# A change to a kernel

A Trainium2 kernel in raw Bass. Each change is traced through the code before it is run; then its result is given, and at the end why.

## The inputs

From the reference program:

~~~python
D_MODEL = 1024
BATCH = 1
SEQ = 512
DEPTH = 1
DEC_BATCH = 1
DEC_SEQ = 64
PAST_LEN = 1024
CHUNK = 64
N_META = 16
POOL_W = D_MODEL // 2
POOL_WINDOWS = (2, 4, 8, 16)
N_POOL_GROUPS = len(POOL_WINDOWS)
POOL_GC = POOL_W // N_POOL_GROUPS
POOL_STATE = max(POOL_WINDOWS) - 1
SB_HEADS = 8
SB_HEAD_DIM = 64
ATTN_W = SB_HEADS * SB_HEAD_DIM
QBLOCK = 128
D_FF = 4 * D_MODEL
IN_W = POOL_W + 3 * ATTN_W + 2 * D_MODEL
LN_EPS = 1e-5
ALPHA = (2.0 * DEPTH) ** 0.25
BETA_INIT = (8.0 * DEPTH) ** -0.25
SB_SCALE = SB_HEAD_DIM ** -0.5
kernel_name = "hybrid_pool_stickbreak_streaming_step"
_drawn_inputs = setup_inputs
def setup_inputs(seed: int = 0) -> dict:
    key = jax.random.key(seed)
    ks = jax.random.split(key, 24)
    def nrm(k, shape, scale):
        return jax.random.normal(k, shape, jnp.float32) * scale
    return {
        "x_prompt": nrm(ks[0], (BATCH, SEQ, D_MODEL), 1.0),
        "x_sample": nrm(ks[1], (DEC_BATCH, DEC_SEQ, D_MODEL), 1.0),
        "cache_k": nrm(ks[2], (DEPTH, DEC_BATCH, PAST_LEN, SB_HEADS, SB_HEAD_DIM), 1.0),
        "cache_v": nrm(ks[3], (DEPTH, DEC_BATCH, PAST_LEN, SB_HEADS, SB_HEAD_DIM), 1.0),
        "state_pool": nrm(ks[4], (DEPTH, DEC_BATCH, POOL_STATE, POOL_W), 1.0),
        "meta": nrm(ks[5], (N_META, D_MODEL), 1.0),
        "ln_in_g": 1.0 + nrm(ks[6], (D_MODEL,), 0.05),
        "ln_in_b": nrm(ks[7], (D_MODEL,), 0.02),
        "w_in": nrm(ks[8], (DEPTH, D_MODEL, IN_W), D_MODEL ** -0.5),
        "b_in": nrm(ks[9], (DEPTH, IN_W), 0.02),
        "w_pool_grp": nrm(ks[10], (DEPTH, N_POOL_GROUPS, POOL_GC, POOL_GC), POOL_GC ** -0.5),
        "pool_scale": 1.0 + nrm(ks[11], (DEPTH, POOL_W), 0.1),
        "w_br_pool": nrm(ks[12], (DEPTH, POOL_W, D_MODEL), POOL_W ** -0.5 * BETA_INIT),
        "w_br_attn": nrm(ks[13], (DEPTH, ATTN_W, D_MODEL), ATTN_W ** -0.5 * BETA_INIT),
        "w_out": nrm(ks[14], (DEPTH, D_MODEL, D_MODEL), D_MODEL ** -0.5 * BETA_INIT),
        "b_out": nrm(ks[15], (DEPTH, D_MODEL), 0.02),
        "ln1_g": 1.0 + nrm(ks[16], (DEPTH, D_MODEL), 0.05),
        "ln1_b": nrm(ks[17], (DEPTH, D_MODEL), 0.02),
        "w_mlp1": nrm(ks[18], (DEPTH, D_MODEL, D_FF), D_MODEL ** -0.5 * BETA_INIT),
        "b_mlp1": nrm(ks[19], (DEPTH, D_FF), 0.02),
        "w_mlp2": nrm(ks[20], (DEPTH, D_FF, D_MODEL), D_FF ** -0.5 * BETA_INIT),
        "b_mlp2": nrm(ks[21], (DEPTH, D_MODEL), 0.02),
        "ln2_g": 1.0 + nrm(ks[22], (DEPTH, D_MODEL), 0.05),
        "ln2_b": nrm(ks[23], (DEPTH, D_MODEL), 0.02),
    }
def setup_inputs(seed=0):
    import zlib
    import numpy as np
    out = dict(_drawn_inputs(seed))
    spreads = {}
    factors = {'cache_k': 8.0,
     'cache_v': 3.957,
     'state_pool': 4.142,
     'ln_in_b': 2.737,
     'pool_scale': 3.919,
     'b_out': 3.435,
     'ln1_b': 2.84,
     'b_mlp1': 6.828,
     'b_mlp2': 3.356,
     'ln2_b': 2.912}
    for name, (base, spread) in spreads.items():
        noise = np.random.default_rng([zlib.crc32(name.encode()), seed]).standard_normal(out[name].shape)
        drawn = base * np.exp(spread * noise) if base else spread * noise
        out[name] = __import__('jax').numpy.asarray(drawn.astype(out[name].dtype))
    for name, factor in factors.items():
        out[name] = (out[name] * factor).astype(out[name].dtype)
    return out
~~~

## The kernel

This version passes the check below. Parts that the changes do not touch are left out, as marked.

~~~python
from contextlib import ExitStack
import concourse.bass as bass
from concourse import mybir
F32 = mybir.dt.float32
F32R = mybir.dt.float32r
BF16 = mybir.dt.bfloat16
ALU = mybir.AluOpType
ACT = mybir.ActivationFunctionType
P = 128
D_MODEL, META, SEQ, DEC, PAST = 1024, 16, 512, 64, 1024
HEADS, HD = 8, 64
ATTN_W, POOL_W, D_FF = HEADS * HD, 512, 4096
POOL_WINDOWS = (2, 4, 8, 16)
STATE = max(POOL_WINDOWS) - 1
T = META + SEQ + DEC
TA = SEQ + DEC
HT, HA = T // 2, TA // 2
KC = D_MODEL // P
PAIRS = HEADS // 2
ALPHA = 2.0 ** 0.25
SB_SCALE = HD ** -0.5
LN_EPS = 1e-5
NEG = -1.0e30
BANK = 512
# ... lines 25 to 29 left out
RAW, SPLIT = 4, 2
# ... lines 31 to 36 left out
GROUPS, OPS = 4, 7
# ... lines 38 to 54 left out
V_BIN, V_PSCALE, V_BOUT = 0, 32, 36
V_LNIN_G, V_LNIN_B, V_LN1_G, V_LN1_B, V_LN2_G, V_LN2_B = 44, 52, 60, 68, 76, 84
V_B1, V_B2, V_COUNT = 92, 124, 132
C_U, C_Q, C_K, C_GATE = 0, 4, 8, 16
# ... lines 59 to 93 left out
LAG = 4
# ... lines 95 to 102 left out
def encoder_step(nc, x, wstream, w2_d, vecs_d, bv_d, kc_d, vc_d, state_d, wpool_d, y_out, k_out, v_out, s_out):
    with ExitStack() as ctx:
        base = 16512
        def sb(name, shape, dt, at):
            return nc.alloc_sbuf_tensor_at(name, [P] + shape, dt, offset=base + 4 * at)
        def sem(name):
            return ctx.enter_context(nc.semaphore(name))
# ... lines 110 to 126 left out
        wpool = sb("wpool", [4, P], F32, 19232)
        A0 = 19744
        kcache = sb("kcache", [PAIRS, PAST], F32, A0)
        vcache = sb("vcache", [8, ATTN_W], F32, A0 + 4096)
# ... lines 131 to 143 left out
        inv_d = sb("inv_d", [P], F32, A0 + 32832)
# ... lines 145 to 163 left out
        stay_hi = [sb(f"stay_hi{i}", [2, UNIT], F32R, A0 + at) for i, at in enumerate((4608, 9216, 18432))]
        stay_lo = [sb(f"stay_lo{i}", [2, UNIT], F32R, A0 + at + 2 * UNIT) for i, at in enumerate((4608, 9216, 18432))]
        r1 = sb("r1", [KC, TA], F32, A0)
        sum1, sumsq1, var1, rstd1, mean1 = (
            sb(name, [TA], F32, A0 + 27968 + i * TA)
            for i, name in enumerate(("sum1", "sumsq1", "var1", "rstd1", "mean1")))
# ... lines 170 to 175 left out
        sum2, sumsq2, var2, rstd2, mean2 = (
            sb(name, [TA], F32, A0 + 23040 + i * TA)
            for i, name in enumerate(("sum2", "sumsq2", "var2", "rstd2", "mean2")))
        sq2 = sb("sq2", [2, TA], F32, A0 + 23040 + 5 * TA)
        first_r2 = sb("first_r2", [TA], F32R, A0 + 23040 + 7 * TA)
        k2_hi = sb("k2_hi", [UNIT], F32R, A0 + 16192)
        k2_lo = sb("k2_lo", [UNIT], F32R, A0 + 17216)
# ... lines 183 to 193 stand in the diff
        lin = ctx.enter_context(nc.psum_tensor("lin", [P, 2, BANK], F32))
        small = ctx.enter_context(nc.psum_tensor("small", [P, BANK], F32))
        zf = z[:, :, :].rearrange("p b n -> p (b n)")
        vecs_in, bv_in, wpool_in = sem("vecs_in"), sem("bv_in"), sem("wpool_in")
        kc_in, vc_in, state_in = sem("kc_in"), sem("vc_in"), sem("state_in")
        x_in = [[sem(f"x_in{h}_{k}") for k in range(KC // 2)] for h in range(2)]
        unit_in = [sem(f"unit_in{s}") for s in range(RAW)]
        hi_split, lo_split = sem("hi_split"), sem("lo_split")
        half_done, unit_done = sem("half_done"), sem("unit_done")
        bank_free = [sem("bank_free0"), sem("bank_free1")]
        made, consts = sem("made"), sem("consts")
        q_zero, bq8_done = sem("q_zero"), sem("bq8_done")
        v_ready, k_stored, v_stored, s_stored, y_stored = (
            sem("v_ready"), sem("k_stored"), sem("v_stored"), sem("s_stored"), sem("y_stored"))
        qk_done, abs_done, expn_done, ln_done, sp_done = (
            sem("qk_done"), sem("abs_done"), sem("expn_done"), sem("ln_done"), sem("sp_done"))
        sphi_done, splo_done, run_done, tri_done, w_done, pv_done = (
            sem("sphi_done"), sem("splo_done"), sem("run_done"), sem("tri_done"), sem("w_done"), sem("pv_done"))
        attn_hi_done, attn_lo_done = sem("attn_hi_done"), sem("attn_lo_done")
        win_done, ust_done, pooled = sem("win_done"), sem("ust_done"), sem("pooled")
        pool_mm, pool_scaled, pool_hi_done, pool_lo_done = (
# ... lines 215 to 224 stand in the diff
            sem("n1_prep1"), sem("n1_prep"), sem("n1_first"), sem("n1_shift"), sem("n1_d0"))
        n1_sq, n1_sum, n1_sumsq, n1_terms = sem("n1_sq"), sem("n1_sum"), sem("n1_sumsq"), sem("n1_terms")
        n1_msq, n1_mean, n1_var, n1_guess, n1_rstd = (
            sem("n1_msq"), sem("n1_mean"), sem("n1_var"), sem("n1_guess"), sem("n1_rstd"))
        n1_centred_v, n1_centred_g, n1_scaled, n1_hi, n1_lo = (
            sem("n1_centred_v"), sem("n1_centred_g"), sem("n1_scaled"), sem("n1_hi"), sem("n1_lo"))
        ones_made = sem("ones_made")
        r2_based, b2_made = sem("r2_based"), sem("b2_made")
        set_in = [[sem(f"set_in{e}_{i}") for i in range(4)] for e in range(2)]
        s_made, s_hi, s_lo, op_done, r_added = (
            sem("s_made"), sem("s_hi"), sem("s_lo"), sem("op_done"), sem("r_added"))
        t_made, ones_2_made = sem("t_made"), sem("ones_2_made")
        n2_first, n2_shift, n2_d0, n2_terms = sem("n2_first"), sem("n2_shift"), sem("n2_d0"), sem("n2_terms")
        n2_sq, n2_sum, n2_sumsq = ([sem(f"{n}{h}") for h in range(2)] for n in ("n2_sq", "n2_sum", "n2_sumsq"))
        n2_msq, n2_mean, n2_var, n2_guess, n2_rstd = (
            sem("n2_msq"), sem("n2_mean"), sem("n2_var"), sem("n2_guess"), sem("n2_rstd"))
        n2_centred_v, n2_centred_g, n2_scaled, n2_out = (
            sem("n2_centred_v"), sem("n2_centred_g"), sem("n2_scaled"), sem("n2_out"))
        f_hi_done, f_sq_done, f_lo_done = sem("f_hi_done"), sem("f_sq_done"), sem("f_lo_done")
        class Norm:
            def __init__(self, name, width, r_at, tmp_at, g, b, col, direct, by_dve, sq_slots=2):
# ... lines 246 to 257 left out
                self.s = {s: sem(f"{name}_{s}") for s in names}
# ... lines 259 to 269 left out
                return z[:, 2, 0:self.hw] if h == 0 else small[:, 0:self.hw]
            def mean_bank(self, h):
                return z[:, h, 0:self.hw]
            def sq_bank(self, h):
                return xo[:, h, 0:self.hw]
# ... lines 275 to 281 stand in the diff
            if m < 2:
                return whi[:, m, :], wlo[:, m, :]
            return (k2_hi[:, :], k2_lo[:, :]) if m == 2 else (k3_hi[:, :], k3_lo[:, :])
        def r0_mean(h):
# ... lines 286 to 295 stand in the diff
        def f_op(o, i, part):
            return f_ops[:, PAIR_AT[i], o, part, :]
        def op_home(o):
            if o % 3 == 0:
                return third_hi[:, :], third_lo[:, :]
# ... lines 301 to 358 left out
        def v_bank(t):
            return xo[:, t, :] if t < 2 else lin[:, t - 2, :] if t < 4 else small[:, :]
        @block.sync
        def _(sp):
            def load_unit(q4, j, first=False):
                if not first:
                    sp.wait_ge(lo_split, (q4 - 1) * RAW + j + 1)
                sp.dma_start(raw[:, j, :], wstream[q4 * RAW + j]).then_inc(unit_in[j], 16)
            for h in range(2):
# ... lines 368 to 382 stand in the diff
            def load_set(s, g, i):
                sp.dma_start(w_set[g % 2][:, i, :], w2_d[s, g, i]).then_inc(set_in[g % 2][i], 16)
            for s in range(2):
                end = U_MLP1[s] + PASS_UNITS[s]
                for i, u in ((AL, end - 4), (DE, end - 3), (BE, end - 2), (GA, end - 2)):
                    sp.wait_ge(lo_split, u + 1)
                    load_set(s, 0, i)
                sp.wait_ge(f_lo_done, F_TILES * (s + 1))
                for i in (BE, AL, DE, GA):
                    load_set(s, 1, i)
                for g in range(2, GROUPS):
                    o = OPS * (GROUPS * s + g - 2)
                    sp.wait_ge(s_made, 4 * (GROUPS * s + g - 2) + 4)
                    load_set(s, g, BE)
                    sp.wait_ge(s_lo, o + 5)
                    load_set(s, g, AL)
                    sp.wait_ge(s_lo, o + 6)
                    load_set(s, g, DE)
                    sp.wait_ge(s_lo, o + 7)
                    load_set(s, g, GA)
                sp.wait_ge(s_lo, OPS * (GROUPS * s + 3))
                for j in range(RAW):
                    load_unit((U_MLP1[s + 1]) // RAW, j, first=True)
                with sp.Fori(U_MLP1[s + 1] // RAW + 1, (U_MLP1[s + 1] + PASS_UNITS[s + 1]) // RAW + 2 * s) as q4:
                    for j in range(RAW):
                        load_unit(q4, j)
            for h in range(2):
                for k in range(KC):
                    sp.wait_ge(n2_out, KC * h + k + 1)
                    sp.dma_start(y_out[:, k, half(h)], r2[:, k, half(h)]).then_inc(y_stored, 16)
            sp.wait_ge(y_stored, 2 * 16 * KC)
            sp.wait_ge(k_stored, 16)
            sp.wait_ge(v_stored, 32)
            sp.wait_ge(s_stored, 16)
        @block.tensor
        def _(pe):
            def split_ready(q4, j):
                pe.wait_ge(lo_split, 4 * q4 + j + 1)
# ... lines 421 to 444 left out
            def linear_pair(u, n, hi, lo, col, hw, chunk_ready=None, between=None):
# ... lines 446 to 448 left out
                for h in range(2):
# ... lines 450 to 456 left out
                    for e, k in steps:
# ... lines 458 to 462 left out
                        if chunk_ready is not None and e == 0:
# ... lines 464 to 467 left out
                        if (h, e, k) == (1, 0, 2) and between is not None:
                            between()
            def norm_shift(ln, h):
                pe.matmul(ln.shift_bank(h), inv_d[:, :], ln.r[:, 0, ln.cols(h)], start=True, stop=True)\
                    .then_inc(ln.s["shift_mm"], 1)
            def norm_sums(ln, h):
                c = ln.cols(h)
                if ln.direct:
                    pe.wait_ge(ln.s["sum"], ln.direct - 1)
                    pe.matmul(ln.mean_bank(h), inv_d[:, :], ln.sum[:, 0, c], start=True, stop=False)
                    pe.wait_ge(ln.s["sumsq"], ln.direct - 1)
                    pe.matmul(ln.sq_bank(h), inv_d[:, :], ln.sumsq[:, 0, c], start=True, stop=False)
                for i, k in enumerate(range(ln.direct, KC)):
                    pe.wait_ge(*ln.d_ready(h, i))
                    pe.matmul(ln.mean_bank(h), inv_d[:, :], ln.r[:, k, c], start=(k == 0), stop=(k == KC - 1))
# ... lines 483 to 511 stand in the diff
                        if k == 0:
                            pe.wait_ge(lo_split, m0 + 1)
                            if 2 * h + m0 // 2:
                                pe.wait_ge(bank_free[0], N_K + 2 * h + m0 // 2)
                        pe.wait_ge(n0_lo, KC * h + k + 1)
                        last = keys_half(m0, h, k)
                        if k == KC - 1:
                            last.then_inc(done, 1)
                    if k >= LAG:
                        if k == LAG:
                            pe.wait_ge(lo_split, m0 + 2)
# ... lines 523 to 532 stand in the diff
            for m in range(4):
                linear(1, m, N_Q + m, h_hi, h_lo, META, HA)
            def values():
                for j in range(4):
                    split_ready(2, j)
# ... lines 538 to 548 left out
            def linear_half(u, h):
                if u < U_GATE:
                    n, col, hw = N_U + u - U_U, 0, HT
# ... lines 552 to 562 left out
            def scores(i):
                if i == 0:
                    pe.wait_ge(kc_in, 16)
                    pe.wait_ge(made, 11)
# ... lines 567 to 628 left out
            def weighted_values(i):
                pe.wait_ge(w_done, 2 * i + 1)
                if i < 3:
                    if i == 0:
                        pe.wait_ge(vc_in, 16)
# ... lines 634 to 821 left out
            def end_half(m, h):
                home = end_home(m)
                bank, before = out_bank(m, h)
                if h == 0:
                    pe.wait_ge(lo_split, U_MLP2 + m + 1)
# ... lines 827 to 853 left out
        def _(act):
            def apart():
                act.wait_ge(consts, 1)
            def split(q4, j):
# ... lines 858 to 860 left out
                nc.scalar.activation(whi[:, j % SPLIT, :], raw[:, j, :], ACT.Copy).then_inc(hi_split, 1)
            def split_kept(u, home, free):
                act.wait_ge(unit_in[u % RAW], 16 * (u // RAW + 1))
                act.wait_ge(unit_done, free)
                nc.scalar.activation(home[0], raw[:, u % RAW, :], ACT.Copy).then_inc(hi_split, 1)
            def split_next(q4, j):
                split(q4 + (j + 1) // 4, (j + 1) % 4)
            def split_end(m):
                u = U_MLP2 + m
                act.wait_ge(unit_in[u % RAW], 16 * (u // RAW + 1))
                act.wait_ge(unit_done, U_MLP2 + (-1, 0, 0, 0, 1, 2, 0, 0)[m])
                nc.scalar.activation(end_home(m)[0], raw[:, u % RAW, :], ACT.Copy).then_inc(hi_split, 1)
# ... lines 873 to 883 left out
            def square_half(ln, k, h):
# ... lines 885 to 887 left out
                nc.scalar.activation(ln.sq[:, k % 2, ln.cols(h)], ln.r[:, k, ln.cols(h)], ACT.Square)\
                    .then_inc(ln.s["half_sq"], 1)
            def mean_out(ln, h):
                act.wait_ge(*ln.count("terms", h, ln.terms))
                nc.scalar.activation(ln.var[:, 0, ln.cols(h)], ln.mean_bank(h), ACT.Square)\
                    .then_inc(ln.s["msq"], 1)
                nc.scalar.activation(ln.mean[:, 0, ln.cols(h)], ln.mean_bank(h), ACT.Copy)\
                    .then_inc(ln.s["mean"], 1)
            def root(ln, h):
# ... lines 897 to 899 left out
                nc.scalar.activation(rstd, ln.var[:, 0, c], ACT.Ln).then_inc(ln.s["guess"], 1)
# ... lines 901 to 903 left out
                nc.scalar.activation(ln.sumsq[:, 0, c], rstd, ACT.Square).then_inc(ln.s["guess"], 1)
            def norm_hi(ln, k, h):
                act.wait_ge(*ln.count("scaled", h, k + 1))
                c = ln.cols(h)
                out = h_hi[:, k, ln.col + c.start:ln.col + c.stop]
# ... lines 909 to 931 stand in the diff
                nc.scalar.activation(guess0[:, c], rstd0[:, c], ACT.Square).then_inc(n0_guess, 1)
            def norm0_hi(k, h):
                act.wait_ge(n0_scaled, KC * h + k + 1)
                nc.scalar.activation(h_hi[:, k, half0(h)], r0[:, k, half0(h)], ACT.Identity, bias=vec(V_LNIN_B + k))\
                    .then_inc(n0_hi, 1)
            def split_keys(m):
                act.wait_ge(unit_in[m], 16)
                nc.scalar.activation(key_home(m)[0], raw[:, m, :], ACT.Copy).then_inc(hi_split, 1)
            def key_out(m, h):
                if h:
                    act.wait_ge(unit_done, U_K + m + 1)
                else:
# ... lines 944 to 977 stand in the diff
            norm0_hi(2, 1)
            norm0_hi(3, 1)
            key_out(3, 0)
            for k in range(4, KC):
                norm0_hi(k, 1)
# ... lines 983 to 985 left out
            nc.scalar.activation(whi[:, 0, :], raw[:, 0, :], ACT.Copy).then_inc(hi_split, 1)
# ... lines 987 to 989 left out
            for m in range(4):
                split_next(1, m)
                act.wait_ge(half_done, N_Q + m + 1)
                nc.scalar.activation(q_t[:, m, 0:HA], lin[:, 0, 0:HA], ACT.Identity, bias=bq8[:, m:m + 1],
                                     scale=SB_SCALE).then_inc(bank_free[0], 1)
            act.wait_ge(made, 7)
            nc.scalar.activation(tri_r[:, :], tri[:, :], ACT.Copy)
            nc.scalar.activation(below_r[:, :], below[:, :], ACT.Copy).then_inc(consts, 1)
# ... lines 998 to 1008 left out
            def logarithm(i, p):
# ... lines 1010 to 1012 left out
                nc.scalar.activation(at, at, ACT.Ln, bias=1.0).then_inc(ln_done, 1)
# ... lines 1014 to 1021 left out
            def pool_output_hi():
                act.wait_ge(pool_scaled, 5)
                act.wait_ge(k_stored, 16)
                nc.scalar.activation(pool_hi[:, :, 0:SEQ], u_t[:, :, META:UP], ACT.Copy).then_inc(pool_hi_done, 1)
                nc.scalar.activation(pool_hi[:, :, SEQ:TA], u_t[:, :, UP + STATE:UT], ACT.Copy)\
                    .then_inc(pool_hi_done, 1)
            def sums_hi(i):
                for p, (a, b) in enumerate(pieces(i)):
# ... lines 1030 to 1038 left out
                    nc.scalar.activation(out, src, ACT.Copy).then_inc(sphi_done, 1)
# ... lines 1040 to 1049 left out
            def head_out_hi(i):
# ... lines 1051 to 1053 left out
                if i == 2:
                    for e in range(2):
                        rows = slice(64 * e, 64 * e + 64)
                        src = small[rows, :].rearrange("p (c n) -> p c n", c=PAIRS)[:, :, 64 * e:64 * e + 64]
                        nc.scalar.activation(attn_hi[rows, :, SEQ:TA], src, ACT.Copy).then_inc(attn_hi_done, 1)
                else:
                    nc.scalar.activation(attn_hi[:, (i - 3) // 2, 0:SEQ], pair_out, ACT.Copy).then_inc(attn_hi_done, 1)
            def after_half(u, h):
                if h:
                    split((u + 2) // 4, (u + 2) % 4)
                elif u < U_GATE:
                    m = u - U_U
                    act.wait_ge(half_done, N_U + m + 1)
                    nc.scalar.activation(u_t[:, m, 0:HT], lin[:, 0, 0:HT], ACT.Identity,
                                         bias=vec(V_BIN + C_U + m)).then_inc(bank_free[0], 1)
                else:
                    m = u - U_GATE
                    act.wait_ge(half_done, N_GATE + m + 1)
                    nc.scalar.activation(gates[:, m // KC, m % KC, 0:HA], lin[:, 0, 0:HA], ACT.Identity,
                                         bias=vec(V_BIN + C_GATE + m)).then_inc(bank_free[0], 1)
# ... lines 1074 to 1114 left out
            def residual_hi(m):
                act.wait_ge(bank_free[0], N_BR + m + 1)
                act.wait_ge(bank_free[1], N_BR + m + 1)
                nc.scalar.activation(r1[:, m, :], h_hi[:, m, META:T].bitcast(F32), ACT.Identity,
                                     bias=vec(V_BOUT + m), scale=ALPHA).then_inc(n1_prep1, 1)
# ... lines 1120 to 1163 left out
            def norm1_hi(k, h):
                act.wait_ge(n1_scaled, KC * h + k + 1)
                nc.scalar.activation(h_hi[:, k, META + h * HA:META + (h + 1) * HA], r1[:, k, half(h)], ACT.Identity,
                                     bias=vec(V_LN1_B + k)).then_inc(n1_hi, 1)
# ... lines 1168 to 1314 left out
            def square2(m, h):
# ... lines 1316 to 1318 left out
                nc.scalar.activation(sq2[:, m % 2, half(h)], r2[:, m, half(h)], ACT.Square).then_inc(n2_sq[h], 1)
            def mean2_out(h):
                act.wait_ge(n2_terms, h + 1)
                nc.scalar.activation(var2[:, half(h)], r2_mean(h), ACT.Square).then_inc(n2_msq, 1)
                nc.scalar.activation(mean2[:, half(h)], r2_mean(h), ACT.Copy).then_inc(n2_mean, 1)
            def root2(h):
                c = half(h)
                act.wait_ge(n2_var, 2 * h + 2)
                nc.scalar.activation(rstd2[:, c], var2[:, c], ACT.Ln).then_inc(n2_guess, 1)
# ... lines 1328 to 1330 left out
                nc.scalar.activation(sumsq2[:, c], rstd2[:, c], ACT.Square).then_inc(n2_guess, 1)
# ... lines 1332 to 1364 left out
        def _(dve):
            tt = nc.vector.tensor_tensor
            stt = nc.vector.scalar_tensor_tensor
            def split(q4, j):
                dve.wait_ge(hi_split, 4 * q4 + j + 1)
                tt(wlo[:, j % SPLIT, :], raw[:, j, :], whi[:, j % SPLIT, :].bitcast(F32), ALU.subtract)\
                    .then_inc(lo_split, 1)
            def split_next(q4, j):
                split(q4 + (j + 1) // 4, (j + 1) % 4)
            def split_end(m):
                u, home = U_MLP2 + m, end_home(m)
                dve.wait_ge(hi_split, u + 1)
                tt(home[1], raw[:, u % RAW, :], home[0].bitcast(F32), ALU.subtract).then_inc(lo_split, 1)
            def split_kept(u, home):
                dve.wait_ge(hi_split, u + 1)
                tt(home[1], raw[:, u % RAW, :], home[0].bitcast(F32), ALU.subtract).then_inc(lo_split, 1)
            def norm_shift(ln, h):
                dve.wait_ge(ln.s["shift_mm"], h + 1)
                nc.vector.tensor_scalar(ln.shift[:, 0, ln.cols(h)], ln.shift_bank(h), D_MODEL / P, None,
                                        ALU.mult).then_inc(ln.s["shift"], 1)
# ... lines 1385 to 1403 left out
            def inverse(ln, h):
                c = ln.cols(h)
                dve.wait_ge(*ln.count("guess", h, 3))
                stt(out=ln.sumsq[:, 0, c], in0=ln.var[:, 0, c], scalar=-0.5, in1=ln.sumsq[:, 0, c],
                    op0=ALU.mult, op1=ALU.mult).then_inc(ln.s["rstd"], 1)
                dve.wait_ge(*ln.count("rstd", h, 1))
                stt(out=ln.rstd[:, 0, c], in0=ln.sumsq[:, 0, c], scalar=1.5, in1=ln.rstd[:, 0, c],
                    op0=ALU.add, op1=ALU.mult).then_inc(ln.s["rstd"], 1)
                dve.wait_ge(*ln.count("rstd", h, 2))
            def norm_scale(ln, k, h):
# ... lines 1414 to 1418 left out
                stt(out=ln.r[:, k, c], in0=ln.r[:, k, c], scalar=vec(ln.g + k), in1=ln.rstd[:, 0, c],
                    op0=ALU.mult, op1=ALU.mult).then_inc(ln.s["scaled"], 1)
            def norm_lo(ln, k, h):
# ... lines 1422 to 1424 left out
                stt(out=h_lo[:, k, cc], in0=ln.r[:, k, c], scalar=vec(ln.b + k), in1=h_hi[:, k, cc].bitcast(F32),
                    op0=ALU.add, op1=ALU.subtract).then_inc(ln.s["lo"], 1)
            def scale_half(ln, h, between=None):
                for k in range(KC):
                    norm_scale(ln, k, h)
                    if k:
                        norm_lo(ln, k - 1, h)
# ... lines 1432 to 1472 stand in the diff
                stt(out=h_lo[:, k, half0(h)], in0=r0[:, k, half0(h)], scalar=vec(V_LNIN_B + k),
                    in1=h_hi[:, k, half0(h)].bitcast(F32), op0=ALU.add, op1=ALU.subtract).then_inc(n0_lo, 1)
            def split_keys(m):
                home = key_home(m)
# ... lines 1477 to 1512 stand in the diff
                scale0(k, 1)
                norm0_lo(k - 1, 1)
            norm0_lo(7, 1)
            nc.vector.tensor_scalar(bq8[:, :], vecs[:, V_BIN + C_Q:V_BIN + C_Q + 4], SB_SCALE, None, ALU.mult)\
                .then_inc(bq8_done, 1)
            def add_bias(out, src, col, freed=None):
                op = nc.vector.tensor_scalar(out, src, vec(col), None, ALU.add)
                if freed is not None:
# ... lines 1521 to 1523 left out
            for m in range(4):
                split_next(1, m)
                dve.wait_ge(unit_done, U_Q + m + 1)
                nc.vector.tensor_scalar(q_t[:, m, HA:SEQ], lin[:, 1, 0:SEQ - HA], vec(V_BIN + C_Q + m), SB_SCALE,
                                        ALU.add, ALU.mult)
                for e in range(2):
                    rows = slice(64 * e, 64 * e + 64)
                    last = nc.vector.tensor_scalar(q_s[rows, 2 * m + e, :], lin[rows, 1, SEQ - HA:HA],
                                                   vecs[rows, V_BIN + C_Q + m:V_BIN + C_Q + m + 1], SB_SCALE,
                                                   ALU.add, ALU.mult)
                last.then_inc(bank_free[1], 1)
            def softplus(i):
                n = pieces_before(i)
                def add(out, term, first):
# ... lines 1538 to 1543 left out
                    tt(out, out, term, ALU.add).then_inc(run_done, 1)
# ... lines 1545 to 1610 left out
            def values_out():
                dve.wait_ge(unit_done, U_V + 4)
                dve.wait_ge(bv_in, 16)
                for t in (2, 3, 4, 0, 1):
                    tt(v_t[:, t, :], v_bank(t), bv[:, :], ALU.add).then_inc(v_ready, 1)
# ... lines 1616 to 1821 left out
            def weight_sum(s, g, n):
                w, done = w_set[g % 2], GROUPS * s + g
# ... lines 1824 to 1897 left out
            def add_half(m, h):
                bank, _ = out_bank(m, h)
# ... lines 1900 to 1903 left out
                tt(r2[:, m, half(h)], lin[:, bank, 0:HA], r2[:, m, half(h)], ALU.add).then_inc(bank_free[bank], 1)
            def first_shifted2(h):
                dve.wait_ge(n2_shift, h + 1)
                tt(r2[:, 0, half(h)], r2_shift(h), r2[:, 0, half(h)], ALU.add).then_inc(n2_d0, 1)
            def variance2(h):
# ... lines 1909 to 1913 left out
                nc.vector.tensor_scalar(var2[:, c], var2[:, c], LN_EPS, None, ALU.max).then_inc(n2_var, 1)
            def centre2(h):
                dve.wait_ge(n2_mean, h + 1)
                for k in range(BY_DVE2[h]):
                    tt(r2[:, k, half(h)], r2[:, k, half(h)], r2_mean(h), ALU.subtract).then_inc(n2_centred_v, 1)
# ... lines 1919 to 1927 left out
            def scale2(k, h):
# ... lines 1929 to 1932 left out
                stt(out=r2[:, k, half(h)], in0=r2[:, k, half(h)], scalar=vec(V_LN2_G + k), in1=r2_shift(h),
                    op0=ALU.mult, op1=ALU.mult).then_inc(n2_scaled, 1)
# ... lines 1935 to 1962 left out
            variance2(1)
            centre2(1)
            inverse2(1)
            for k in range(KC):
                scale2(k, 1)
# ... lines 1968 to 1974 stand in the diff
                for k in range(max(first, ln.by_dve[h]), stop):
                    nc.gpsimd.tensor_tensor(ln.r[:, k, c], ln.r[:, k, c], ln.mean[:, 0, c], ALU.subtract)\
                        .then_inc(ln.s["centred_g"], 1)
            def lo_part(u):
# ... lines 1979 to 2002 stand in the diff
            pool.wait_ge(made, 5)
            nc.gpsimd.affine_select(out=tri[:, :], in_=tri[:, :], compare_op=ALU.is_ge, fill=0.0, base=0,
                                    pattern=[[-1, P]], channel_multiplier=1).then_inc(made, 1)
            nc.gpsimd.affine_select(out=below[:, :], in_=below[:, :], compare_op=ALU.is_ge, fill=0.0, base=-1,
                                    pattern=[[1, P]], channel_multiplier=-1).then_inc(made, 1)
            nc.gpsimd.affine_select(out=ident[:, :], in_=ident[:, :], compare_op=ALU.not_equal, fill=1.0, base=0,
# ... lines 2009 to 2014 stand in the diff
                                    base=-1, pattern=[[1, P]], channel_multiplier=-1).then_inc(made, 1)
            lead = UP - META - TAIL
            nc.gpsimd.affine_select(out=mask_tail[:, :], in_=mask_tail[:, :], compare_op=ALU.is_ge, fill=NEG,
                                    base=-lead, pattern=[[0, META]], channel_multiplier=1)
            nc.gpsimd.affine_select(out=mask_new[:, :, :], in_=mask_new[:, :, :], compare_op=ALU.is_ge, fill=NEG,
# ... lines 2020 to 2022 left out
            nc.gpsimd.affine_select(out=mask_tail[:, :], in_=mask_tail[:, :], compare_op=ALU.is_ge, fill=NEG,
                                    base=lead - 1, pattern=[[1, META]], channel_multiplier=-1).then_inc(made, 1)
            nc.gpsimd.affine_select(out=mask_new[:, :, :], in_=mask_new[:, :, :], compare_op=ALU.is_ge, fill=NEG,
                                    base=P - DEC - 1, pattern=[[0, HEADS], [1, DEC]], channel_multiplier=-1)\
                .then_inc(made, 1)
# ... lines 2028 to 2036 left out
            pool.dma_start(v_out[4 * P:T, :], v_t[4 * P - TAIL:P, 4, :]).then_inc(v_stored, 16)
# ... lines 2038 to 2042 left out
            done = 2
            for g, w in enumerate(POOL_WINDOWS):
                src, reach = u_t[:, g, :], 1
                while reach < w:
# ... lines 2047 to 2050 left out
                    pool.wait_ge(win_done, done)
# ... lines 2052 to 2055 left out
                pool.wait_ge(win_done, done)
# ... lines 2057 to 2060 left out
                if g < 3:
                    last.then_inc(win_done, 1)
                    done += 1
                    pool.wait_ge(win_done, done)
            last.then_inc(pooled, 1)
            pool.dma_start(s_out, ust[:, :, :]).then_inc(s_stored, 16)
            def add_chunk(ln, k, par):
                pool.wait_ge(ln.s["d"], k + 1)
                first = isinstance(k, int) and k == 1
# ... lines 2070 to 2180 left out
~~~

## The check

Each version is built for the chip and then run in the instruction-level simulator with its race detector on. The run must end, and the outputs must be finite and agree with the reference within bounds. A version can fail by a data race, a semaphore race, a deadlock, NaN or inf, wrong values, a read of memory that it has not written, or a refusal by the build. The simulator fills memory that was never written with NaN and refuses most reads of bytes that still belong to an earlier tile.

## Change 1, to the kernel above

~~~diff
--- before.py
+++ after.py
@@ -183,11 +183,11 @@
         k3_hi = sb("k3_hi", [UNIT], F32R, A0 + 8192)
         k3_lo = sb("k3_lo", [UNIT], F32R, A0 + 31776)
         r0 = sb("r0", [KC, T], F32, A0 + 18752)
-        var0, rstd0, mean0, guess0 = (
-            sb(name, [T], F32, A0 + 23488 + i * T) for i, name in enumerate(("var0", "rstd0", "mean0", "guess0")))
-        pair0 = sb("pair0", [KC // 2, T], F32, A0 + 23488 + 4 * T)
-        sq0 = sb("sq0", [6, T], F32, A0 + 23488 + 8 * T)
-        ones_f = sb("ones_f", [P], F32, 18824)
+        rstd0, guess0 = (sb(name, [T], F32, A0 + 23488 + i * T) for i, name in enumerate(("rstd0", "guess0")))
+        mean0 = sb("mean0", [HT], F32, A0 + 23488 + 2 * T)
+        pair0 = sb("pair0", [KC // 2, HT], F32, A0 + 23488 + 3 * T)
+        sq0 = sb("sq0", [KC, T], F32, A0 + 23488 + 5 * T)
+        eps0 = sb("eps0", [1], F32, 18824)
         z = ctx.enter_context(nc.psum_tensor("z", [P, 5, BANK], F32))
         xo = z[:, 3:5, :]
         pair_out = z[:, 4, :]
@@ -215,10 +215,9 @@
             sem("pool_mm"), sem("pool_scaled"), sem("pool_hi_done"), sem("pool_lo_done"))
         sig_done, br_summed, mix_hi_done, mix_lo_done = (
             sem("sig_done"), sem("br_summed"), sem("mix_hi_done"), sem("mix_lo_done"))
-        pair_added, pair_sq_added = sem("pair_added"), sem("pair_sq_added")
-        n0_shift, n0_sq, n0_terms, n0_d = sem("n0_shift"), sem("n0_sq"), sem("n0_terms"), sem("n0_d")
-        n0_msq, n0_mean, n0_var, n0_guess, n0_rstd = (
-            sem("n0_msq"), sem("n0_mean"), sem("n0_var"), sem("n0_guess"), sem("n0_rstd"))
+        pair_added = sem("pair_added")
+        n0_summed, n0_sq, n0_sq_v, n0_terms = sem("n0_summed"), sem("n0_sq"), sem("n0_sq_v"), sem("n0_terms")
+        n0_mean, n0_guess, n0_rstd = sem("n0_mean"), sem("n0_guess"), sem("n0_rstd")
         n0_centred_v, n0_centred_g, n0_scaled, n0_hi, n0_lo = (
             sem("n0_centred_v"), sem("n0_centred_g"), sem("n0_scaled"), sem("n0_hi"), sem("n0_lo"))
         n1_prep1, n1_prep, n1_first, n1_shift, n1_d0 = (
@@ -275,7 +274,10 @@
         block = ctx.enter_context(nc.Block())
         def vec(col):
             return vecs[:, bass.ds(col, 1)]
-        BY_DVE0 = (5, 4)
+        BY_DVE0 = (6, 8)
+        SQ_ACT0 = (0, 1, 2, 6, 3, 4)
+        SQ_DVE0 = (5, 7)
+        WARM = 14
         def half0(h):
             return slice(h * HT, (h + 1) * HT)
         def key_home(m):
@@ -286,10 +288,8 @@
             return z[:, h, 0:HT]
         def r0_sq(h):
             return xo[:, h, 0:HT]
-        def r0_shift(h):
+        def r0_rstd(h):
             return z[:, 2, 0:HT] if h == 0 else small[:, 0:HT]
-        def sq0_slot(k):
-            return k % 6
         KEPT2 = 2
         BY_DVE2 = (4, 6)
         ADDS2 = (7, 6)
@@ -368,15 +368,16 @@
                 for k in range(KC // 2):
                     c = half0(h)
                     sp.dma_start(r0[:, 2 * k:2 * k + 2, c], x[:, 2 * k:2 * k + 2, c]).then_inc(x_in[h][k], 16)
-            for j in range(RAW):
-                load_unit(0, j, first=True)
+                for j in range(2 * h, 2 * h + 2):
+                    load_unit(0, j, first=True)
+            load_unit(1, 0)
+            load_unit(1, 1)
             sp.dma_start(bv[:, :], bv_d).then_inc(bv_in, 16)
             sp.dma_start(kcache[:, :, :], kc_d).then_inc(kc_in, 16)
-            load_unit(1, 0)
-            load_unit(1, 1)
-            sp.dma_start(vcache[:, :, :], vc_d).then_inc(vc_in, 16)
             load_unit(1, 2)
             load_unit(1, 3)
+            sp.dma_start(vcache[:, :, :], vc_d).then_inc(vc_in, 16)
+            sp.dma_start(wpool[:, :, :], wpool_d).then_inc(wpool_in, 16)
             with sp.Fori(2, (U_MLP1[0] + PASS_UNITS[0]) // RAW) as q4:
                 for j in range(RAW):
                     load_unit(q4, j)
@@ -483,29 +484,35 @@
                     pe.wait_ge(*ln.count("half_sq", h, i + 1))
                     pe.matmul(ln.sq_bank(h), inv_d[:, :], ln.sq[:, k % 2, c], start=(k == 0), stop=(k == KC - 1))\
                         .then_inc(ln.s["terms"], 1)
-            def x_shift(h):
-                pe.wait_ge(x_in[h][0], 16)
-                pe.matmul(r0_shift(h), ones_f[:, :], r0[:, 0, half0(h)], start=True, stop=True).then_inc(n0_shift, 1)
-            def pair_sums(h, p):
-                c, start, stop = half0(h), p == 0, p == KC // 2 - 1
-                pe.wait_ge(pair_added, h * (KC // 2) + p + 1)
-                pe.matmul(r0_mean(h), inv_d[:, :], pair0[:, p, c], start=start, stop=stop)
-                pe.wait_ge(pair_sq_added, h * (KC // 2) + p + 1)
-                pe.matmul(r0_sq(h), inv_d[:, :], sq0[:, sq0_slot(2 * p), c], start=start, stop=stop)\
-                    .then_inc(n0_terms, 1)
-            pe.wait_ge(made, 2)
-            x_shift(0)
-            pair_sums(0, 0)
-            x_shift(1)
-            for p in range(1, KC // 2):
-                pair_sums(0, p)
+            def warm():
+                pe.matmul(lin[:, 1, 0:P], inv_d[:, :], inv_d[:, :], start=True, stop=True)
+            def square_sum(h, slot, first, last):
+                op = pe.matmul(r0_sq(h), inv_d[:, :], sq0[:, slot, half0(h)], start=first, stop=last)
+                if last:
+                    op.then_inc(n0_terms, 1)
+            pe.wait_ge(made, 1)
+            for _ in range(WARM):
+                warm()
+            for p in range(KC // 2):
+                pe.wait_ge(pair_added, p + 1)
+                op = pe.matmul(r0_mean(0), inv_d[:, :], pair0[:, p, :], start=p == 0, stop=p == KC // 2 - 1)
+            op.then_inc(n0_summed, 1)
+            for n, k in enumerate(SQ_ACT0):
+                pe.wait_ge(n0_sq, n + 1)
+                square_sum(0, k, n == 0, False)
+            pe.wait_ge(n0_sq_v, 3)
+            square_sum(0, SQ_DVE0[0], False, True)
+            for k in range(KC):
+                pe.wait_ge(x_in[1][k // 2], 16)
+                op = pe.matmul(r0_mean(1), inv_d[:, :], r0[:, k, half0(1)], start=k == 0, stop=k == KC - 1)
+            op.then_inc(n0_summed, 1)
             def keys_half(m, h, k):
                 w_h, w_l = key_home(m)
                 out, c = lin[:, m % 2, 0:HT], half0(h)
                 pe.matmul(out, w_h[:, bass.ts(k, P)], h_hi[:, k, c], start=k == 0, stop=False)
                 pe.matmul(out, w_h[:, bass.ts(k, P)], h_lo[:, k, c], start=False, stop=False)
                 return pe.matmul(out, w_l[:, bass.ts(k, P)], h_hi[:, k, c], start=False, stop=k == KC - 1)
-            def keys_pair(m0, h):
+            def keys_pair(m0, h, between=None):
                 done = unit_done if h else half_done
                 for k in range(KC + LAG):
                     if k < KC:
@@ -523,10 +530,14 @@
                             if 2 * h + m0 // 2:
                                 pe.wait_ge(bank_free[1], N_K + 2 * h + m0 // 2)
                         last = keys_half(m0 + 1, h, k - LAG)
-                last.then_inc(done, 1)
-            keys_pair(0, 0)
-            for p in range(KC // 2):
-                pair_sums(1, p)
+                        if k == KC + LAG - 1:
+                            last.then_inc(done, 1)
+                    if between is not None and 1 <= k <= KC:
+                        between(k - 1)
+            def square_sum1(k):
+                pe.wait_ge(n0_sq, len(SQ_ACT0) + k + 1)
+                square_sum(1, k, k == 0, k == KC - 1)
+            keys_pair(0, 0, square_sum1)
             keys_pair(2, 0)
             keys_pair(0, 1)
             keys_pair(2, 1)
@@ -909,23 +920,19 @@
                 nc.scalar.activation(out, ln.r[:, k, c], ACT.Identity, bias=vec(ln.b + k))\
                     .then_inc(ln.s["hi"], 1)
             act.dma_start(vecs[:, :], vecs_d).then_inc(vecs_in, 16)
-            act.dma_start(wpool[:, :, :], wpool_d).then_inc(wpool_in, 16)
             use_tables(EXP_AND_LN)
+            def centred0(k, h):
+                if k < BY_DVE0[h]:
+                    act.wait_ge(n0_centred_v, BY_DVE0[0] * h + k + 1)
+                else:
+                    act.wait_ge(n0_centred_g, k - BY_DVE0[h] + 1)
             def square0(k, h):
-                act.wait_ge(n0_d, KC * h + k + 1)
-                if k >= 6:
-                    act.wait_ge(n0_terms, h * (KC // 2) + 1)
-                elif h and k < 2:
-                    act.wait_ge(n0_terms, KC // 2)
-                nc.scalar.activation(sq0[:, sq0_slot(k), half0(h)], r0[:, k, half0(h)], ACT.Square).then_inc(n0_sq, 1)
-            def mean0_out(h):
-                act.wait_ge(n0_terms, (h + 1) * (KC // 2))
-                nc.scalar.activation(var0[:, half0(h)], r0_mean(h), ACT.Square).then_inc(n0_msq, 1)
-                nc.scalar.activation(mean0[:, half0(h)], r0_mean(h), ACT.Copy).then_inc(n0_mean, 1)
+                centred0(k, h)
+                nc.scalar.activation(sq0[:, k, half0(h)], r0[:, k, half0(h)], ACT.Square).then_inc(n0_sq, 1)
             def root0(h):
                 c = half0(h)
-                act.wait_ge(n0_var, 2 * h + 2)
-                nc.scalar.activation(rstd0[:, c], var0[:, c], ACT.Ln).then_inc(n0_guess, 1)
+                act.wait_ge(n0_terms, h + 1)
+                nc.scalar.activation(rstd0[:, c], r0_sq(h), ACT.Ln, bias=eps0[:, :]).then_inc(n0_guess, 1)
                 act.wait_ge(n0_guess, 3 * h + 1)
                 nc.scalar.activation(rstd0[:, c], rstd0[:, c], ACT.Exp, scale=-0.5).then_inc(n0_guess, 1)
                 act.wait_ge(n0_guess, 3 * h + 2)
@@ -944,34 +951,25 @@
                     act.wait_ge(half_done, N_K + m + 1)
                 nc.scalar.activation(k_t[:, m, half0(h)], lin[:, m % 2, 0:HT], ACT.Identity,
                                      bias=vec(V_BIN + C_K + m)).then_inc(bank_free[m % 2], 1)
-            for k in range(KC):
+            act.wait_ge(n0_summed, 1)
+            nc.scalar.activation(mean0[:, :], r0_mean(0), ACT.Copy).then_inc(n0_mean, 1)
+            for k in SQ_ACT0:
                 square0(k, 0)
             split_keys(0)
             split_keys(1)
-            mean0_out(0)
-            for k in range(3):
-                square0(k, 1)
+            act.wait_ge(made, 2)
             root0(0)
             act.wait_ge(vecs_in, 16)
             norm0_hi(0, 0)
-            square0(3, 1)
-            norm0_hi(1, 0)
-            square0(4, 1)
-            norm0_hi(2, 0)
-            square0(5, 1)
-            norm0_hi(3, 0)
-            split_keys(2)
-            norm0_hi(4, 0)
-            norm0_hi(5, 0)
-            norm0_hi(6, 0)
-            norm0_hi(7, 0)
-            split_keys(3)
+            for k in range(1, KC):
+                norm0_hi(k, 0)
+                square0(k - 1, 1)
+                if k in (4, 6):
+                    split_keys(k // 2)
+            square0(7, 1)
             key_out(0, 0)
-            square0(6, 1)
-            square0(7, 1)
+            root0(1)
             key_out(1, 0)
-            mean0_out(1)
-            root0(1)
             norm0_hi(0, 1)
             norm0_hi(1, 1)
             key_out(2, 0)
@@ -1432,41 +1430,45 @@
                     if between is not None:
                         between(k)
                 norm_lo(ln, KC - 1, h)
-            def shifted0(k, h):
+            def add_pair(p):
+                dve.wait_ge(x_in[0][p], 16)
+                tt(pair0[:, p, :], r0[:, 2 * p, half0(0)], r0[:, 2 * p + 1, half0(0)], ALU.add).then_inc(pair_added, 1)
+            def centre0(k, h):
                 if k == 0:
-                    dve.wait_ge(n0_shift, h + 1)
-                dve.wait_ge(x_in[h][k // 2], 16)
-                tt(r0[:, k, half0(h)], r0[:, k, half0(h)], r0_shift(h), ALU.subtract).then_inc(n0_d, 1)
-            def add_pair_sq(p, h):
-                c, slot = half0(h), sq0_slot(2 * p)
-                dve.wait_ge(n0_sq, KC * h + 2 * p + 2)
-                tt(sq0[:, slot, c], sq0[:, slot, c], sq0[:, slot + 1, c], ALU.add).then_inc(pair_sq_added, 1)
-            def variance0(h):
-                c = half0(h)
-                dve.wait_ge(n0_msq, h + 1)
-                stt(out=var0[:, c], in0=r0_sq(h), scalar=LN_EPS, in1=var0[:, c], op0=ALU.add, op1=ALU.subtract)\
-                    .then_inc(n0_var, 1)
-                dve.wait_ge(n0_var, 2 * h + 1)
-                nc.vector.tensor_scalar(var0[:, c], var0[:, c], LN_EPS, None, ALU.max).then_inc(n0_var, 1)
-            def centre0(h):
-                dve.wait_ge(n0_mean, h + 1)
-                for k in range(BY_DVE0[h]):
-                    tt(r0[:, k, half0(h)], r0[:, k, half0(h)], r0_mean(h), ALU.subtract).then_inc(n0_centred_v, 1)
+                    dve.wait_ge(n0_summed, h + 1)
+                    dve.wait_ge(x_in[h][KC // 2 - 1], 16)
+                tt(r0[:, k, half0(h)], r0[:, k, half0(h)], r0_mean(h), ALU.subtract).then_inc(n0_centred_v, 1)
+            def squares_0():
+                a, b = SQ_DVE0
+                dve.wait_ge(n0_centred_v, BY_DVE0[0])
+                tt(sq0[:, a, half0(0)], r0[:, a, half0(0)], r0[:, a, half0(0)], ALU.mult).then_inc(n0_sq_v, 1)
+                dve.wait_ge(n0_centred_g, KC - BY_DVE0[0])
+                tt(sq0[:, b, half0(0)], r0[:, b, half0(0)], r0[:, b, half0(0)], ALU.mult).then_inc(n0_sq_v, 1)
+                dve.wait_ge(n0_sq_v, 2)
+                tt(sq0[:, a, half0(0)], sq0[:, a, half0(0)], sq0[:, b, half0(0)], ALU.add).then_inc(n0_sq_v, 1)
             def inverse0(h):
-                c = half0(h)
+                c, out = half0(h), r0_rstd(h)
+                dve.wait_ge(n0_terms, h + 1)
+                nc.vector.tensor_scalar(out, r0_sq(h), LN_EPS, -0.5, ALU.add, ALU.mult).then_inc(n0_rstd, 1)
                 dve.wait_ge(n0_guess, 3 * h + 3)
-                stt(out=guess0[:, c], in0=var0[:, c], scalar=-0.5, in1=guess0[:, c], op0=ALU.mult, op1=ALU.mult)\
-                    .then_inc(n0_rstd, 1)
-                dve.wait_ge(n0_rstd, 2 * h + 1)
-                stt(out=r0_shift(h), in0=guess0[:, c], scalar=1.5, in1=rstd0[:, c], op0=ALU.add, op1=ALU.mult)\
-                    .then_inc(n0_rstd, 1)
-                dve.wait_ge(n0_rstd, 2 * h + 2)
+                dve.wait_ge(n0_rstd, 3 * h + 1)
+                tt(out, out, guess0[:, c], ALU.mult).then_inc(n0_rstd, 1)
+                dve.wait_ge(n0_rstd, 3 * h + 2)
+                stt(out=out, in0=out, scalar=1.5, in1=rstd0[:, c], op0=ALU.add, op1=ALU.mult).then_inc(n0_rstd, 1)
+                dve.wait_ge(n0_rstd, 3 * h + 3)
+            def square_taken0(k, h):
+                if h:
+                    return n0_sq, len(SQ_ACT0) + k + 1
+                if k in SQ_DVE0:
+                    return n0_sq_v, SQ_DVE0.index(k) + 1
+                return n0_sq, SQ_ACT0.index(k) + 1
             def scale0(k, h):
                 if k < BY_DVE0[h]:
                     dve.wait_ge(n0_centred_v, BY_DVE0[0] * h + k + 1)
                 else:
-                    dve.wait_ge(n0_centred_g, (KC - BY_DVE0[0]) * h + k - BY_DVE0[h] + 1)
-                stt(out=r0[:, k, half0(h)], in0=r0[:, k, half0(h)], scalar=vec(V_LNIN_G + k), in1=r0_shift(h),
+                    dve.wait_ge(n0_centred_g, k - BY_DVE0[h] + 1)
+                dve.wait_ge(*square_taken0(k, h))
+                stt(out=r0[:, k, half0(h)], in0=r0[:, k, half0(h)], scalar=vec(V_LNIN_G + k), in1=r0_rstd(h),
                     op0=ALU.mult, op1=ALU.mult).then_inc(n0_scaled, 1)
             def norm0_lo(k, h):
                 dve.wait_ge(n0_hi, KC * h + k + 1)
@@ -1477,36 +1479,23 @@
                 dve.wait_ge(hi_split, m + 1)
                 tt(home[1], raw[:, m, :], home[0].bitcast(F32), ALU.subtract).then_inc(lo_split, 1)
             for p in range(KC // 2):
-                shifted0(2 * p, 0)
-                shifted0(2 * p + 1, 0)
-                if p:
-                    add_pair_sq(p - 1, 0)
-            add_pair_sq(3, 0)
-            for k in range(KC):
-                shifted0(k, 1)
-            variance0(0)
-            centre0(0)
+                add_pair(p)
+            for k in range(BY_DVE0[0]):
+                centre0(k, 0)
+            squares_0()
+            split_keys(0)
             inverse0(0)
             dve.wait_ge(vecs_in, 16)
             scale0(0, 0)
-            scale0(1, 0)
-            for k in range(2, KC):
-                norm0_lo(k - 2, 0)
+            for k in range(1, KC):
                 scale0(k, 0)
-                if k == 3:
-                    dve.wait_ge(lo_split, 2)
-                    add_pair_sq(0, 1)
-                if k == 5:
-                    add_pair_sq(1, 1)
-                if k == 6:
-                    add_pair_sq(2, 1)
-            norm0_lo(6, 0)
+                centre0(k - 1, 1)
+                norm0_lo(k - 1, 0)
+            centre0(7, 1)
             norm0_lo(7, 0)
+            dve.wait_ge(lo_split, 2)
             split_keys(2)
-            add_pair_sq(3, 1)
             split_keys(3)
-            variance0(1)
-            centre0(1)
             inverse0(1)
             scale0(0, 1)
             for k in range(1, KC):
@@ -1968,7 +1957,7 @@
         @block.gpsimd
         def _(pool):
             nc.gpsimd.memset(inv_d[:, :], 1.0 / D_MODEL).then_inc(made, 1)
-            nc.gpsimd.memset(ones_f[:, :], 1.0 / P).then_inc(made, 1)
+            nc.gpsimd.memset(eps0[:, :], LN_EPS).then_inc(made, 1)
             def centre(ln, h, first=0, stop=KC):
                 pool.wait_ge(*ln.count("mean", h, 1))
                 c = ln.cols(h)
@@ -1979,24 +1968,12 @@
                 pool.wait_ge(hi_split, u + 1)
                 nc.gpsimd.tensor_tensor(wlo[:, u % SPLIT, :], raw[:, u % RAW, :],
                                         whi[:, u % SPLIT, :].bitcast(F32), ALU.subtract).then_inc(lo_split, 1)
-            def add_pair(p, h):
-                c = half0(h)
-                pool.wait_ge(n0_d, KC * h + 2 * p + 2)
-                nc.gpsimd.tensor_tensor(pair0[:, p, c], r0[:, 2 * p, c], r0[:, 2 * p + 1, c], ALU.add)\
-                    .then_inc(pair_added, 1)
-            def centre0(h):
-                pool.wait_ge(n0_mean, h + 1)
-                for k in range(BY_DVE0[h], KC):
-                    nc.gpsimd.tensor_tensor(r0[:, k, half0(h)], r0[:, k, half0(h)], mean0[:, half0(h)], ALU.subtract)\
-                        .then_inc(n0_centred_g, 1)
-            for p in range(KC // 2):
-                add_pair(p, 0)
-            lo_part(0)
+            pool.wait_ge(n0_mean, 1)
+            for k in range(BY_DVE0[0], KC):
+                nc.gpsimd.tensor_tensor(r0[:, k, half0(0)], r0[:, k, half0(0)], mean0[:, :], ALU.subtract)\
+                    .then_inc(n0_centred_g, 1)
+            pool.wait_ge(lo_split, 1)
             lo_part(1)
-            centre0(0)
-            for p in range(KC // 2):
-                add_pair(p, 1)
-            centre0(1)
             nc.gpsimd.memset(tri[:, :], -1.0).then_inc(made, 1)
             nc.gpsimd.memset(below[:, :], -1.0).then_inc(made, 1)
             nc.gpsimd.memset(ident[:, :], 0.0).then_inc(made, 1)
@@ -2009,6 +1986,7 @@
                                     pattern=[[-1, P]], channel_multiplier=1).then_inc(made, 1)
             nc.gpsimd.memset(mask_diag[:, :], 0.0)
             nc.gpsimd.memset(mask_tail[:, :], 0.0)
+            pool.wait_ge(n0_guess, 4)
             nc.gpsimd.memset(mask_new[:, :, :], 0.0).then_inc(win_done, 1)
             pool.wait_ge(win_done, 1)
             nc.gpsimd.affine_select(out=mask_diag[:, :], in_=mask_diag[:, :], compare_op=ALU.is_ge, fill=NEG,
~~~

### Trace

**Step 1. The hunks in order.**
- Allocations: `var0` and `ones_f` go. `rstd0`, `guess0`, `pair0` (now [4, HT]) and `sq0` (now [8, T]) are re-placed, `mean0` is now [HT], and `eps0` comes in at 18824.
- Semaphores: `n0_shift`, `n0_d`, `n0_msq`, `n0_var`, `pair_sq_added` go; `n0_summed`, `n0_sq_v` come.
- Constants: `BY_DVE0 = (6, 8)`, `SQ_ACT0`, `SQ_DVE0`, `WARM`. `r0_shift` becomes `r0_rstd`, on bank z2 or `small`.
- Sync: load order changes, and `wpool` moves here from the ACT queue.
- PE: warm matmuls to `lin` bank 1, pair sums for half 0, squares of centred data, eight direct sums for half 1, and a `between` hook in `keys_pair`.
- ACT: squares after centring; Ln straight from PSUM with bias `eps0`; new order.
- DVE: pair adds, centring, two squares, a new inverse, new order.
- Pool: centres k=6,7 of half 0, does `lo_part(1)`, and waits `n0_guess` 4 before `mask_new`.

**Step 2. Space.** HT=296, T=592. Relative to A0, `r0` is 18752..23488, `rstd0` ..24080, `guess0` ..24672, `mean0` 24672..24968, `pair0` 25264..26448, `sq0` 26448+4736=31184. `k3_lo` starts at 31776 and `inv_d` at 32832. The old block reached 31776, so the new one lies inside it. `eps0` takes one word of the old `ones_f`.

**Step 3. Statistics of half 0.** DVE `add_pair(p)` waits `x_in[0][p]` and increments `pair_added` to 1..4. PE waits p+1, accumulates z0 with start at p=0 and stop at p=3, and raises `n0_summed` to 1. Can centring overwrite `r0` before the sums are taken? `centre0(0,0)` waits `n0_summed` 1, which follows the last pair matmul; DVE itself waited on all four loads. Pool's k=6,7 wait `n0_mean` 1, which ACT raises after `n0_summed` 1, and they read `mean0`. The chain closes.

**Step 4. Squares of half 0.** ACT takes k=0,1,2,6,3,4. For k=6 it waits `n0_centred_g` 1, otherwise `n0_centred_v` k+1. `n0_sq` ends at 6. DVE squares slots 5 and 7 (`n0_sq_v` 1, 2), waits 2, and adds into slot 5 (3). PE sums the six ACT slots, waits `n0_sq_v` 3, adds slot 5 and raises `n0_terms` to 1. All eight chunks count once. Every slot is separate, so nothing is reused.

**Step 5. Values.** The bank holds the mean of (x-mean)². ACT forms Ln(v+eps), Exp(-0.5·), then its square. DVE forms -0.5(v+eps), multiplies by the square, adds 1.5, and multiplies by the guess: one Newton step for the inverse root. `LN_EPS` in `ADD, MULT` order is right. `eps0` is written by Pool's second memset and ACT waits `made` 2. The `made` count stays at two before `tri`, so later constants of 5, 7 and 11 keep their meaning.

**Step 6. Operand rules.** `tensor_scalar` reads one PSUM operand and writes fp32 PSUM. `tt(out, out, guess0)` and the `stt` each have one PSUM tensor input. `scale0` has `r0` in SBUF and `r0_rstd` in PSUM. The same-engine chain is guarded by `n0_rstd` 3h+1, 3h+2, 3h+3. ACT's in-place chain is guarded by `n0_guess`.

**Step 7. Half 1.** PE waits `x_in[1][k//2]`, sums eight raw chunks into z1 and raises `n0_summed` to 2. `centre0(0,1)` waits 2, so raw data is read before it is overwritten. `n0_centred_v` runs 7..14, and ACT waits 6+k+1. `n0_sq` runs 7..14; PE's `square_sum1(k)` waits 6+k+1. `scale0(k,1)` waits for both. For half 0, `scale0` k=5 waits `n0_sq_v` 1, k=6 waits `n0_sq` 4, k=7 waits `n0_sq_v` 2. Each in-place write follows its square.

**Step 8. Deadlock?** ACT k=1: `norm0_hi(1,0)` needs `n0_scaled` 2, and `square0(0,1)` needs `n0_centred_v` 7. DVE issues scale(1), centre(0,1), then `norm0_lo(0)`, which needs `n0_hi` 1, already issued. Last trip, k=7: the same shape; then `centre0(7,1)` feeds `square0(7,1)`. PE in `keys_pair(0,0)` at k=1 needs `n0_lo` 2 and then `n0_sq` 7. At k=7 it raises `half_done`; at k=8, `square_sum1(7)` needs 14. ACT's `key_out(0,0)` comes after all squares, so it holds nothing up. `root0(1)` needs `n0_terms` 2 from k=8, and `key_out(1,0)` needs the end at k=11. The moved `last.then_inc` fires at k=11, once. DVE splits units 2 and 3 before `inverse0(1)`, so `keys_pair(2,0)` gets `lo_split` 3. No cycle.

**Step 9. `lo_split` order.** DVE makes 1; Pool waits 1 and makes 2; DVE waits 2 and makes 3, 4. Increments from two engines are ordered. Sync's `load_unit(1,0)` and `(1,1)` wait 1 and 2, after ACT consumed the first `unit_in` value. `load_unit(1,2)` ahead of `vcache` needs only `lo_split` 3. `wpool_in` still gets its 16.

**Step 10. Pool's earlier memsets.** `mask_new` waits `n0_guess` 4, meaning `n0_terms` 2, so all reads of `pair0` and `sq0` are over. Of the re-placed buffers, only `rstd0` and `guess0` stay live, at 23488..24672, where the passing version kept `var0` and `rstd0` live at the same stage. `tri`, `below`, `ident`, `mask_diag` and `mask_tail` now run earlier, and their addresses are left out; the printed lines show no clash.

**Step 11. PSUM banks.** Warm matmuls write `lin` 1, and the key group there restarts with start=True on the same engine. Key groups and `square_sum1` use different banks (`lin`, z4), so no start flag clears another group. Which pairs of engines meet in one bank? ACT's copy of `r0_mean(0)` and DVE's `centre0` both start from `n0_summed` 1, both reading z0. Likewise, ACT's Ln of `r0_sq(h)` and DVE's first op of `inverse0` both read bank 3+h after `n0_terms`. The passing version had `centre0` wait for `n0_mean`; that order is gone. The Trainium skill's PSUM page counts ScalarE-read with VectorE-read on one bank and quadrant as a collision on silicon. Nothing orders these reads. As memory hazards they are read against read: neither alters bytes, and a detector of conflicting accesses needs a write. Whether the simulator also flags simultaneous reads is not settled by any printed line. This suspicion stays open.

**Step 12. Weighing.** Values, counts, waits, space and progress all close. The possible first fault is the pair of unordered ACT and DVE reads of z0 and of banks 3 and 4, which would show as a PSUM bank conflict; next is an unseen alias under Pool's early memsets. The riskiest new write is the in-place `scale0`, closed by `dve.wait_ge(*square_taken0(k, h))`. The forecast is a pass, with a data race as the main alternative.

Verdict before the run: it passes the check (chance of passing: 64 in 100).

### Result

The version failed with a data race.

~~~text
PsumBankConflict: PSUM bank conflict (core 0): DVE READ(z) and the earlier Activation READ(z) both use PSUM bank 0, partitions 0-31, and nothing orders them: the earlier instruction is Activation instruction #2 and engine DVE is only synchronized with Activation instructions through #0.
Prior Instruction I-5967 : ACT Activation wait:S[n0_summed]>=1 out=[dt.float32@mean0_135_set:[[296, 128], [1, 296]]] in=[dt.float32@z_set:[[2560, 128], [1, 296]], 0, 1, 0] func=ActivationFunctionType.Copy  update:S[n0_mean]++1
Current Instruction I-7484 : DVE TensorTensor wait:S[x_in0_3]>=16 out=[dt.float32@r0_132_set:[[4736, 128], [1, 296]]] in=[dt.float32@r0_132_set:[[4736, 128], [1, 296]], dt.float32@z_set:[[2560, 128], [1, 296]]] op=AluOpType.subtract  update:S[n0_centred_v]++1
~~~

## Trying a fix

Step 11 found this: `centre0(0, 0)` and the ACT copy behind `n0_mean` both read z bank 0 after `n0_summed` 1, unordered. DVE must wait for `n0_mean` 1. The same slip in `inverse0` against ACT's Ln needs `n0_guess` 3h+1.

~~~diff
--- before.py
+++ after.py
@@ -1436,5 +1436,5 @@
             def centre0(k, h):
                 if k == 0:
-                    dve.wait_ge(n0_summed, h + 1)
+                    dve.wait_ge(*((n0_summed, 2) if h else (n0_mean, 1)))
                     dve.wait_ge(x_in[h][KC // 2 - 1], 16)
                 tt(r0[:, k, half0(h)], r0[:, k, half0(h)], r0_mean(h), ALU.subtract).then_inc(n0_centred_v, 1)
@@ -1449,5 +1449,5 @@
             def inverse0(h):
                 c, out = half0(h), r0_rstd(h)
-                dve.wait_ge(n0_terms, h + 1)
+                dve.wait_ge(n0_guess, 3 * h + 1)
                 nc.vector.tensor_scalar(out, r0_sq(h), LN_EPS, -0.5, ALU.add, ALU.mult).then_inc(n0_rstd, 1)
                 dve.wait_ge(n0_guess, 3 * h + 3)
~~~

ACT raises `n0_mean` and the first `n0_guess` of each half only after its PSUM read, and it waited for PE first, so both new waits also cover PE's writes. Half 1's mean bank has no ACT reader. Neither ACT read needs the DVE work behind its wait, so no deadlock and no changed count. The remaining risk is a fault hidden behind this one, chiefly left-out addresses under Pool's earlier memsets. Chance of passing: 80 in 100.

The patched version passed the check.

The run confirms that both new waits together pass the check; it was not run on a chip. The patch cures the fault. It gives up the overlap of DVE's first `centre0` of half 0 with ACT's copy, and of each `tensor_scalar` in `inverse0` with ACT's `Ln`. The `inverse0` hunk was not run alone, so its need rests on the code. The printed lines show no other place to mend.

## Why change 1 failed

The rule comes from the Trainium skill's PSUM page, and the message agrees: accesses of two engines to one bank and quadrant must be ordered, reads included. Before the change, `centre0` waited for `n0_mean`, and ACT's `Ln` read `var0` in SBUF.

A chip is exposed to harm as well: the page measures ScalarE-read with VectorE-read as `PSUM_COLLISION`, mostly with wrong data, when the accesses overlap, and here one increment starts both.

The trace in hindsight. Step 11 found both pairs, including the reported one, and cited the right rule. It then weakened it: "neither alters bytes, and a detector of conflicting accesses needs a write". The first half is true; the second half was assumed. The check's bank conflict needs no write, as the run shows, so the suspicion that the step left open was the fault.

The removed lines pointed the same way: the old `centre0` held `dve.wait_ge(n0_mean, h + 1)`, and the old `root0` did not read `r0_sq` at all. Both protections went with this change.

Step 12 then wrote that "waits" close, which was false since nothing ordered these two pairs of reads, and it ranked a pass above the fault. Recounted, the space sums of step 2 and the semaphore values of steps 3, 7 and 8 hold. Step 6 was right on operand legality but says nothing of what another engine reads in the same bank. The patched version orders the second pair of step 11 too, though no run reported that pair.

To carry over. When a change drops a wait on ScalarE's completion, or moves a ScalarE or VectorE operand into PSUM, list every pair of engines that touches each bank and quadrant, reads against reads too, and require a chain of semaphores from one access to the other; a shared wait on TensorE's increment does not order them.
